# A change to a kernel

A Trainium2 kernel in raw Bass. Each change is traced through the code before it is run; then its result is given, and at the end why.

## The inputs

From the reference program:

~~~python
D_MODEL = 1024
BATCH = 1
SEQ = 1024
DEPTH = 1
DEC_BATCH = 8
DEC_SEQ = 1
PAST_LEN = 4096
PAGE_SIZE = 128
N_GROUPS = 4
W_GRP = D_MODEL // N_GROUPS
HEAD_DIM = 64
H_A = W_GRP // HEAD_DIM
H_C = W_GRP // HEAD_DIM
H_M = 4
HEAD_DIM_M = W_GRP // H_M
G_B = 4
GB_DIM = W_GRP // G_B
CHUNK = 128
QBLK = 128
C_PAIRS = ((128, 1), (512, 4), (2048, 16))
C_WIN = 2048
N_MEM = 256
N_BUCKETS = 32
MAX_DIST = 2048
CONV_W = 3
D_FF = ((8 * D_MODEL // 3 + 127) // 128) * 128
FORGET_BIAS_MEAN = 2.0
EPS = 1e-6
NEG = -1e30
PROJ_WIDTHS = (W_GRP, W_GRP, W_GRP, H_A, W_GRP, W_GRP, W_GRP, W_GRP, W_GRP, W_GRP)
D_IN = sum(PROJ_WIDTHS)
kernel_name = 'hybrid_fox_sgu_dilated_mem_decoder_step'
_drawn_inputs = setup_inputs
def setup_inputs(seed: int = 0) -> dict:
    key = jax.random.key(seed)
    ks = iter(jax.random.split(key, 40))
    def nrm(shape, scale=1.0):
        return scale * jax.random.normal(next(ks), shape, jnp.float32)
    n_pages = PAST_LEN // PAGE_SIZE
    n_used = DEC_BATCH * n_pages
    n_pool = n_used + (n_used + 3) // 4
    cw = min(C_WIN, PAST_LEN)
    page_table = jax.random.permutation(next(ks), n_pool)[:n_used].reshape(DEC_BATCH, n_pages).astype(jnp.int32)
    return {
        'x_prompt': nrm((BATCH, SEQ, D_MODEL)),
        'x_sample': nrm((DEC_BATCH, DEC_SEQ, D_MODEL)),
        'mem_prompt': nrm((BATCH, N_MEM, D_MODEL)),
        'cache_a_k': nrm((DEPTH, n_pool, PAGE_SIZE, H_A, HEAD_DIM)),
        'cache_a_v': nrm((DEPTH, n_pool, PAGE_SIZE, H_A, HEAD_DIM)),
        'cache_a_logf': jax.nn.log_sigmoid(FORGET_BIAS_MEAN + nrm((DEPTH, n_pool, PAGE_SIZE, H_A))),
        'cache_c_k': nrm((DEPTH, DEC_BATCH, cw, H_C, HEAD_DIM)),
        'cache_c_v': nrm((DEPTH, DEC_BATCH, cw, H_C, HEAD_DIM)),
        'cache_mem_k': nrm((DEPTH, DEC_BATCH, N_MEM, H_M, HEAD_DIM_M)),
        'cache_mem_v': nrm((DEPTH, DEC_BATCH, N_MEM, H_M, HEAD_DIM_M)),
        'state_ffn_conv': nrm((DEPTH, DEC_BATCH, CONV_W - 1, 2 * D_FF)),
        'page_table': page_table,
        'norm_mix': 1.0 + nrm((DEPTH, D_MODEL), 0.02),
        'w_in': nrm((DEPTH, D_MODEL, D_IN), D_MODEL ** -0.5),
        'b_forget': FORGET_BIAS_MEAN + nrm((DEPTH, H_A), 0.5),
        'qk_gain': 1.0 + nrm((DEPTH, 6, HEAD_DIM), 0.02),
        'w_spatial': nrm((DEPTH, G_B, CHUNK, CHUNK), CHUNK ** -0.5),
        'b_spatial': 1.0 + nrm((DEPTH, G_B, CHUNK), 0.1),
        'rel_bias': nrm((N_BUCKETS, H_C), 0.1),
        'norm_mem': 1.0 + nrm((DEPTH, D_MODEL), 0.02),
        'w_mem_kv': nrm((DEPTH, D_MODEL, 2 * W_GRP), D_MODEL ** -0.5),
        'norm_out': 1.0 + nrm((DEPTH, D_MODEL), 0.02),
        'w_out': nrm((DEPTH, D_MODEL, D_MODEL), D_MODEL ** -0.5),
        'norm_ffn': 1.0 + nrm((DEPTH, D_MODEL), 0.02),
        'w_up': nrm((DEPTH, D_MODEL, 2 * D_FF), D_MODEL ** -0.5),
        'conv_w': nrm((DEPTH, CONV_W, 2 * D_FF), CONV_W ** -0.5),
        'conv_b': nrm((DEPTH, 2 * D_FF), 0.02),
        'w_down': nrm((DEPTH, D_FF, D_MODEL), D_FF ** -0.5),
    }
def setup_inputs(seed=0):
    import zlib
    import numpy as np
    out = dict(_drawn_inputs(seed))
    spreads = {}
    factors = {'norm_mix': 2.825,
     'norm_mem': 2.837,
     'norm_out': 3.573,
     'norm_ffn': 2.936,
     'conv_b': 5.106}
    for name, (base, spread) in spreads.items():
        noise = np.random.default_rng([zlib.crc32(name.encode()), seed]).standard_normal(out[name].shape)
        drawn = base * np.exp(spread * noise) if base else spread * noise
        out[name] = jnp.asarray(drawn.astype(out[name].dtype))
    for name, factor in factors.items():
        out[name] = (out[name] * factor).astype(out[name].dtype)
    return out
~~~

## The kernel

This version passes the check below. Parts that the changes do not touch are left out, as marked.

~~~python
import math
import numpy as np
import concourse.bass as bass
from concourse import mybir
from concourse.alu_op_type import AluOpType as ALU
from contextlib import ExitStack
P = 128
DM, SEQ, NSAMP, NMEM = 1024, 1024, 8, 256
COLS = NSAMP + SEQ
KC = DM // P
NT = SEQ // P
WG, HD, NH = 256, 64, 4
DFF = 2816
FT = DFF // P
NGRP = FT // 2
PAGES, PSZ, NPOOL = 32, 128, 320
# ... lines 17 to 19 left out
CH = 344
NR = 2 * SEQ - 1 + P - SEQ
BLK = [(0, 512), (512, 260), (772, 512), (1284, 512), (1796, 512)]
ATT, DIL, MEMG = 0, 1, 2
# ... lines 24 to 72 left out
def build(nc, t):
# ... lines 74 to 78 left out
    with ctx:
        base = (nc.sbuf_base + 31) // 32 * 32
        end = 229344
        cur = [base]
        def at(name, shape, dt=f32, off=None):
            size = int(np.prod(shape[1:])) * 4
            size = (size + 31) // 32 * 32
            o = cur[0] if off is None else off
            if off is None:
                cur[0] += size
            assert o + size <= end, (name, o + size - end)
            return nc.alloc_sbuf_tensor_at(name, list(shape), dt, offset=o), o + size
# ... lines 91 to 95 left out
        rstd_off = cur[0]
# ... lines 97 to 107 left out
        cend = cur[0]
        sbase, o = at("sbase", [P, 2 * FT, NSAMP], f32, cfree + 4160)
        assert o <= cend, (o, cend)
        hhi = keep("hhi", [P, KC, COLS], f32r)
        hoff = cur[0] - KC * COLS * 4
        hlo = keep("hlo", [P, KC, COLS], f32r)
# ... lines 114 to 123 left out
        R = cur[0]
# ... lines 125 to 182 left out
        HC = 258
        H2 = 2 * HC
        Q = R
        x2off = end - KC * COLS * 4
        x2 = at("x2", [P, KC, COLS], f32, x2off)[0]
        XP = {0: 0, 3: 1, 4: 2, 1: 3, 5: 4, 6: 5, 2: 6, 7: 7}
# ... lines 189 to 191 left out
        wohi, o5 = at("wohi", [P, 2, KC, P], f32r, att0 + 256); wolo, o5 = at("wolo", [P, 2, KC, P], f32r, o5)
# ... lines 193 to 195 left out
        b11h, o6 = at("b11h", [P, 4, H2], f32r, Q); b11l, o6 = at("b11l", [P, 4, H2], f32r, o6)
        t1h, o6 = at("t1h", [P, 4, H2], f32r, o6); t1l, o6 = at("t1l", [P, 4, H2], f32r, o6)
        b21h, o6 = at("b21h", [P, 4, H2], f32r, o6); b21l, o6 = at("b21l", [P, 4, H2], f32r, o6)
        set0 = o6
# ... lines 200 to 203 left out
        hlr = at("hlr", [P, KC, COLS], f32, hoff + KC * COLS * 4)[0]
        conv0 = o6
        ua, o6 = at("ua", [P, COLS], f32, o6); ug, o6 = at("ug", [P, COLS], f32, o6)
        va, o6 = at("va", [P, COLS], f32, o6); vg, o6 = at("vg", [P, COLS], f32, o6)
        set1 = o6
        uph[1], o6 = at("uph1", [P, 7, 512], f32r, o6); upl[1], o6 = at("upl1", [P, 7, 512], f32r, o6)
        upr.append(at("upr1", [P, 7, 512], f32, o6 - 14336)[0])
        spare = o6
        assert set0 >= o5 and spare + 8192 <= end
        sqx, o5 = at("sqx", [P, COLS], f32, conv0); sacc, o5 = at("sacc", [P, COLS], f32, o5)
        onesf, o5 = at("onesf", [P, P], f32, o5)
        hgl = at("hgl", [P, COLS + H2], f32, set1 - 6208)[0]
        wost1b, o5 = at("wost1b", [P, KC, P], f32, set1 - 6208 + 576)
        assert o5 <= set1
        stT, o5 = at("stT", [P, 2 * FT, 2, NSAMP], f32, set1 + 544)
        assert o5 <= x2off
        p1c, o5 = at("p1c", [P, H2], f32, cfree); u2c, o5 = at("u2c", [P, H2], f32, o5)
        assert o5 <= cfree + 4160
# ... lines 222 to 244 stand in the diff
            return ca[0:rows, a:b]
        def pv(name, rows=P):
            a, b = PR[name]
# ... lines 248 to 262 left out
        scr_x2 = dram("scr_x2", (KC, P, COLS))
        scr_act = dram("scr_act", (FT, P, COLS))
        scr_rs = dram("scr_rs", (COLS,))
        sems = {}
        def S(name):
            if name not in sems:
                sems[name] = ctx.enter_context(nc.semaphore(name))
            return sems[name]
# ... lines 271 to 278 left out
        WID = [w for _, w in BLK] + [512]
        NORM = {0: (0, 8, 0), 3: (0, 8, 2), 4: (256, 4, 4), 5: (0, 4, 5)}
        COPY = {1: (0, 256), 4: (0, 256), 5: (256, 256)}
# ... lines 282 to 292 left out
        def xwhere(i):
            c0, w = ((516, NMEM), (0, 516), (516, 516))[i // 8]
# ... lines 295 to 297 left out
        TOK = [(t["mem"][0:P], P, 9), (t["mem"][P:2 * P], P, 10), (t["x_sample"], NSAMP, 0)] + \
# ... lines 299 to 301 left out
        def xtotal(i):
            return 16 * (i // 7 + 1)
# ... lines 304 to 340 left out
        NKA = NSAMP * PAGES // 4
# ... lines 342 to 345 left out
        def load_pages(sp, pool, seq, group, slot, pages=range(4), dst=ring, sem="ring_ld"):
# ... lines 347 to 361 left out
        NCM = len(cm)
        def cm_load(sp, dst, i, sem, key):
            g, c, b0 = cm[i]
            if g == DIL:
                src = ck_rows(t["cache_c_" + key], c, b0)
                n = CROWS[c]
            else:
                src = t["cache_mem_" + key][0, b0:b0 + 4, c * P:(c + 1) * P].rearrange("b r h e -> r b (h e)")
# ... lines 370 to 375 left out
        VCOL = [slice(0, HD + 1), slice(HD + 1, 2 * HD + 2)]
        DORD = [4, 5, 6, 7, 0, 1, 2, 3]
        S3_, S1_, S2_, S4_, A11_, A12_, A22_ = range(7)
        PROD = [("P1", 0)]
        for p in range(FT):
            PROD += [("P5", p), ("P6", p), ("P2", p), ("P7", p)] + ([("P1", p + 1)] if p + 1 < FT else []) \
                + [("P4", p), ("P3", p)]
        p_no = {x: n + 1 for n, x in enumerate(PROD)}
        NPROD = len(PROD)
# ... lines 385 to 394 stand in the diff
        OCOL = {ATT: 0, DIL: WG, MEMG: 3 * WG}
        ALTERNATE = [7, 0, 6, 1, 5, 2, 4, 3]
        ALTERNATE_0 = [6, 0, 7, 1, 5, 2, 4, 3]
# ... lines 398 to 401 left out
        def prep_piece(H, s):
            if H + 1 >= len(HEADS):
                return None
            return (PREP_TWO if two(H + 1) else PREP_MEM).get(s)
# ... lines 406 to 420 left out
        NVA = NSAMP * PAGES // 4
# ... lines 422 to 434 left out
        for k_ in range(32, NVA):
            v_step[k_] = max(v_step[k_], M0 + 6)
        V_AT = {}
        for k_, g_ in enumerate(v_step):
            V_AT.setdefault(g_, []).append(k_)
        def v_total(k):
# ... lines 441 to 446 stand in the diff
                SET_END[v_step[k_]] = SET_END.get(v_step[k_], []) + [(vset(k_)[0], k_)]
        K_STEP = {1 + 2 * i: NKP + i for i in range(NKA - NKP)}
        GMAX = [(0, 0, 16, 7, 256), (0, 16, 32, 1, 0), (1, 0, 32, 1, 0), (2, 0, 32, 1, 0)]
        TURN_MAX = {3: 0, 33: 1, 46: 2, 57: 3}
        SEND_MAX = {4: 0, 34: 1, 47: 2, 59: 3}
        CMK_AT = {33 + 2 * i + (2 if i >= 6 else 0): i for i in range(NCM)}
        block = ctx.enter_context(nc.Block())
        @block.sync
        def _(sp):
            sp.dma_start(prm_a[:, :], t["prm"][:, 0:PR["gain"][1]]).then_inc(S("prm_ld"), 16)
            def w_load(q):
                b, kc = divmod(q, KC)
                b -= 1
                src = t["w_in"][0, kc * P:(kc + 1) * P, BLK[b][0]:BLK[b][0] + WID[b]] if b >= 0 else \
# ... lines 461 to 464 left out
            def x_load(i):
                c, w, kc, _ = xwhere(i)
# ... lines 467 to 481 left out
            def tok_load(i):
                src, n, _ = TOK[i]
# ... lines 484 to 676 left out
            upL, dnL = t["w_upL"], t["w_down"]
# ... lines 678 to 680 left out
            def raw(p, slot):
# ... lines 682 to 699 left out
            for d in range(KC):
                x2_store(d)
                if d == KC - 1:
                    sp.wait_ge(S("mv_lo"), 12)
                    sums_load(1)
                    plain_load(1)
                if 4 <= d + 3 < KC:
                    sp.wait_ge(S("wo_split"), d + 2)
                    sp.dma_start(wost(d + 3)[:, :, :], t["w_outL"][DORD[d + 3]]).then_inc(S(f"wgt_ld{(d + 3) % 2}"), 16)
# ... lines 709 to 712 left out
            sp.dma_start(rstd_bc[:, :], bass.AP(scr_rs.tensor, scr_rs.offset, [[0, P], [1, COLS]])).then_inc(S("mid_ld"), 16)
            def act_store(p):
                sp.wait_ge(S("gated"), p + 1)
# ... lines 716 to 774 stand in the diff
            def wait(self, name, c):
                if c > self.cur.get(name, 0):
# ... lines 777 to 780 left out
        def wait_zo_free(e, k):
            n = prompt_no[k]
            if n >= 4:
# ... lines 784 to 786 left out
                done = sum(n_out[x[0]] for x in prompt_no if prompt_no[x] % 4 == n % 4 and prompt_no[x] < n and x[0] != 2)
# ... lines 788 to 790 left out
        def OBANK(x, r):
            b0 = (0, 2, 6, 0, 3, 6, 3, 6, 6)[x]
            v = ps[:, b0:b0 + 2, 0:4 * r]
            return v.rearrange("p b (k c) -> p b k c", k=4)
        def ocols(buf, x):
            tt = XT[x]
            c0, r = (0, NSAMP) if tt == "S" else (NSAMP + tt * P, P)
            return buf[:, :, c0:c0 + r].rearrange("p (b k) c -> p b k c", b=2)
        OPART = (slice(0, NSAMP + 3 * P), slice(NSAMP + 3 * P, NSAMP + 6 * P), slice(NSAMP + 6 * P, COLS))
        def U3(par):
            return ps[:, 3 * par:3 * par + 3, 0:CH]
        def c3(ap):
            return ap.rearrange("p (b c) -> p b c", b=3)
        @block.tensor
        def _(pe):
# ... lines 806 to 1151 left out
            def seven(name, p, slot, lhs, rhs, first, before=None):
                for i in range(4):
# ... lines 1154 to 1156 left out
                    for ch in range(2):
                        out = ps[:, 2 * slot + ch, 0:HC]
                        cs = slice(ch * HC, (ch + 1) * HC)
                        hi_, lo_ = uph[p % 2][:, lhs, i * P:(i + 1) * P], upl[p % 2][:, lhs, i * P:(i + 1) * P]
# ... lines 1161 to 1167 left out
            T1 = lambda i: (t1h[:, i, :], t1l[:, i, :])
            V = lambda i: (hhi[:, i, half1], hlo[:, i, half1])
            T3 = lambda i: (hhi[:, i, half2], hlo[:, i, half2])
            B22 = lambda i: (hhi[:, 4 + i, half1], hlo[:, 4 + i, half1])
            T4 = lambda i: (hhi[:, 4 + i, half2], hlo[:, 4 + i, half2])
# ... lines 1173 to 1180 left out
            for p in range(FT):
# ... lines 1182 to 1191 left out
                else:
                    pe.wait_ge(S("x2_add"), KC)
                seven("P2", p, slotW[p], A12_, B21, True, (14, 14, 14, 15) if f0 else None)
                if f0:
                    pe.wait_ge(S("stat"), KC)
                    for c in range(KC + 1):
                        a = slice(c, c + KC * (P - 1) + 1, KC) if c < KC else slice(COLS - P, COLS)
                        m = pe.matmul(ps[:, 6, c:c + 1], sacc[:, a], onesf[:, 0:1], start=True, stop=True)
                    m.then_inc(S("ms_pe"), 1)
                pe.wait_ge(S("copied"), 3 * p + 2)
                seven("P7", p, slotX[p], S3_, T3, False)
                if p + 1 < FT:
                    p1(p + 1)
                pe.wait_ge(S("copied"), 3 * p + 3)
# ... lines 1206 to 1242 stand in the diff
                w = WAT[q // KC]
                act.wait_ge(S(f"stage_ld{q % 4}"), 16 * (q // 4 + 1))
                if q >= NW:
                    act.wait_ge(S("w_used"), q - NW + 1)
                act.activation(whi[:, wslot(q), 0:w], wst[:, q % 4, 0:w], ACT.Copy).then_inc(S("w_hi"), 1)
            def x_hi(i):
                act.wait_ge(xsem(i), xtotal(i))
# ... lines 1250 to 1252 left out
                act.activation(hhi[:, kc, c], xslot(i), ACT.Copy, scale=gain[:, g, kc:kc + 1]).then_inc(S("x_hi"), 1)
            def tok_square(i):
                _, n, c = TOK[i]
# ... lines 1256 to 1524 left out
            def x_high(dst, src):
                act.activation(dst, src, ACT.Copy).then_inc(S("mv_hi"), 1)
# ... lines 1527 to 1620 left out
            def affine_g(p):
                act.wait_ge(S("c_sum"), 5 * p + 3)
# ... lines 1623 to 1626 left out
            def affine_a(p):
                act.wait_ge(S("c_sum"), 5 * p + 5)
                if p:
                    act.wait_ge(S("act_st"), 16 * p)
                tails(ua, p)
                affine(va, ua, p)
# ... lines 1633 to 1687 stand in the diff
            def link(ins):
                chain[0] += 1
                ins.then_inc(S("dve_chain"), 1)
# ... lines 1691 to 2083 left out
                link(dve.tensor_tensor(by_head(prod8[:, 1, :]), by_head(prod8[:, 1, :]), bc(pv("b0", 8)), ALU.add))
# ... lines 2085 to 2228 left out
            def c2(ap):
                return ap.rearrange("p (b c) -> p b c", b=2)
# ... lines 2231 to 2258 left out
            def x_low(dst, src, hi_, high=None):
                lows[0] += 1
                dve.wait_ge(S("mv_hi"), high or lows[0])
                dve.tensor_tensor(dst, src, hi_.bitcast(f32), ALU.subtract).then_inc(S("mv_lo"), 1)
# ... lines 2263 to 2282 left out
                dve.tensor_tensor(raw(S4_), raw(A12_), raw(S2_), ALU.subtract).then_inc(S("s_vec"), 1)
# ... lines 2284 to 2286 left out
                dve.tensor_tensor(upl[p % 2][:, a:b, :], upr[p % 2][:, a:b, :], uph[p % 2][:, a:b, :].bitcast(f32), ALU.subtract).then_inc(S("st_lo"), 1)
# ... lines 2288 to 2356 left out
                dve.tensor_tensor(c2(ua[:, half1]), slot2(slotW[p]), c2(p1c[:, :]), ALU.add).then_inc(S("c_sum"), 1)
            def c22(p):
                dve.wait_ge(S("copied"), 3 * p + 3)
                dve.tensor_tensor(c2(ug[:, half2]), slot2(slotY[p]), c2(ug[:, half2]), ALU.add).then_inc(S("c_sum"), 1)
# ... lines 2361 to 2370 left out
            def c12(p):
                dve.wait_ge(S("p_done"), p_no["P3", p])
                dve.wait_ge(S("copied"), 3 * p + 2)
                dve.tensor_tensor(c2(ua[:, half2]), slot2(slotY[p]), c2(u2c[:, :]), ALU.add).then_inc(S("c_sum"), 1)
                dve.wait_ge(S("c_sum"), 5 * p + 4)
                dve.tensor_tensor(ua[:, :], ua[:, :], rstd_bc[:, :], ALU.mult).then_inc(S("c_sum"), 1)
            def sample(p, u, v, ft, n):
                dve.scalar_tensor_tensor(out=v[:, 0:NSAMP], in0=u[:, 0:NSAMP], scalar=conv[:, 2, ft:ft + 1],
                                         in1=sbase[:, ft, :], op0=ALU.mult, op1=ALU.add).then_inc(S("tap"), 1)
            def taps(p, u, v, ft, n):
                dve.wait_ge(S("aff"), 2 * p + n)
                dve.scalar_tensor_tensor(out=v[:, NSAMP + 1:COLS], in0=u[:, NSAMP:COLS - 1], scalar=conv[:, 1, ft:ft + 1],
                                         in1=v[:, NSAMP + 1:COLS], op0=ALU.mult, op1=ALU.add).then_inc(S("tap"), 1)
                dve.wait_ge(S("tap"), 6 * p + 1 + 2 * n)
                dve.scalar_tensor_tensor(out=v[:, NSAMP + 2:COLS], in0=u[:, NSAMP:COLS - 2], scalar=conv[:, 0, ft:ft + 1],
                                         in1=v[:, NSAMP + 2:COLS], op0=ALU.mult, op1=ALU.add).then_inc(S("tap"), 1)
            def gated(p):
# ... lines 2388 to 2400 stand in the diff
                    dve.wait_ge(S("act_st"), 16 * p)
                sample(p, ua, va, p, 2)
            def sample_g(p):
                dve.wait_ge(S("c_sum"), 5 * p + 3)
                sample(p, ug, vg, FT + p, 1)
            for c in range(FT):
                more = c + 1 < FT
                if c:
                    c12(c - 1)
# ... lines 2410 to 2423 stand in the diff
                if c:
                    gated(c - 1)
                else:
                    dve.wait_ge(S("ms_cp"), 1)
                    dve.reciprocal(rstd_bc[:, 0:KC + 1], rstd_bc[:, 0:KC + 1]).then_inc(S("stat"), 1)
# ... lines 2429 to 2478 stand in the diff
            chain = [1]
            def inverse_rms(out, src, width, done, value):
                r = src.shape[0]
                n = src.shape[1]
                pool.tensor_scalar(out, src, 1.0 / width, EPS, ALU.mult, ALU.add).then_inc(S("pool_chain"), 1)
                chain[0] += 1
                pool.wait_ge(S("pool_chain"), chain[0])
                pool.tensor_tensor(out, out, nhalf[0:r, 0:n], ALU.pow).then_inc(S(done), 1)
# ... lines 2487 to 2551 left out
            def add_sums(p):
                raw = upr[p % 2]
                pool.wait_ge(S("s_raw"), 16 * (p + 1))
                pool.wait_ge(S("w_raw"), 48 * (p + 1))
                if p == 1:
                    pool.wait_ge(S("mv_lo"), 18)
                pool.tensor_tensor(raw[:, S1_, :], raw[:, S3_, :], raw[:, A22_, :], ALU.add).then_inc(S("s_sum"), 1)
                pool.wait_ge(S("s_sum"), 2 * p + 1)
# ... lines 2560 to 2574 stand in the diff
           conv_w, conv_b, w_down):
    import concourse.bacc as bacc
    from concourse.bass_utils import run_bass_kernel_spmd as run
# ... lines 2578 to 2627 left out
~~~

## The check

Each version is built for the chip and then run in the instruction-level simulator with its race detector on. The run must end, and the outputs must be finite and agree with the reference within bounds. A version can fail by a data race, a semaphore race, a deadlock, NaN or inf, wrong values, a read of memory that it has not written, or a refusal by the build. The simulator fills memory that was never written with NaN and refuses most reads of bytes that still belong to an earlier tile.

## Change 1, to the kernel above

~~~diff
--- before.py
+++ after.py
@@ -222,23 +222,33 @@
         t4b = [at(f"t4b{i}", [P, H2], f32, (cfree, cfree + 2080, u10_0 + 4096)[i])[0] for i in range(3)]
         def wost(d):
             return wost0 if d % 2 == 0 else wost1 if d == 1 else wost1b
-        fh = []
-        for n, o5 in ((0, Q), (1, Q + 8256), (2, set0), (3, set0 + 8256), (4, Q + 16512), (5, Q + 24768), (6, Q + 33024),
-                      (7, Q + 41280), (12, set1), (13, set1 + 8256), (14, set1 + 16512), (19, conv0), (20, conv0 + 8256),
-                      (21, base)):
-            h_, o6 = at(f"fh{n}", [P, COLS], f32r, o5)
-            fh.append((n, h_[:, :], at(f"fl{n}", [P, COLS], f32r, o6)[0][:, :], at(f"fr{n}", [P, COLS], f32, o6)[0][:, :]))
-        fh = {n: (h_, l_, r_) for n, h_, l_, r_ in fh}
-        for j in range(KC):
-            fh[8 + j if j < 4 else 11 + j] = (hhi[:, j, :], hlo[:, j, :], hlr[:, j, :])
-        dst2 = [spare, set0 + 16512]
-        dnh, dnl, dnr = [], [], []
-        for n in range(2):
-            h_, o6 = at(f"dnh{n}", [P, 1024], f32r, dst2[n])
-            dnh.append(h_)
-            dnl.append(at(f"dnl{n}", [P, 1024], f32r, o6)[0])
-            dnr.append(at(f"dnr{n}", [P, 1024], f32, o6)[0])
-        yst = at("yst", [P, COLS], f32, base + 8256)[0]
+        HK = FT // 2
+        A0, A1, A2, A3 = hoff, hoff + 4 * 4128, hoff + KC * COLS * 4, hoff + KC * COLS * 4 + 4 * 4128
+        act_off = [Q + 4128 * i for i in range(4)] + [Q + 33024 + 4128 * i for i in range(4)] + \
+            [A0 + 4128 * i for i in range(4)] + [A2 + 4128 * i for i in range(4)] + [A3 + 4128 * i for i in range(4)] + \
+            [A1, A1 + 4128]
+        act_t = [at(f"act{f}", [P, COLS], f32, act_off[f])[0] for f in range(FT)]
+        wa_off = [Q + 16512 + 2048 * k for k in range(8)] + [set1 + 11 * 2048 + 2048 * i for i in range(3)]
+        w_a = [at(f"wa{k}", [P, 512], f32, wa_off[k])[0] for k in range(HK)]
+        w_b = [at(f"wb{k}", [P, 512], f32, set1 + 2048 * k)[0] for k in range(HK)]
+        bh, bl, wh, wl, wr = [], [], [], [], []
+        for n, o5 in enumerate((set0, set0 + 8256, set0 + 16512, spare)):
+            h_, o6 = at(f"bh{n}", [P, H2], f32r, o5)
+            bh.append(h_)
+            h_, o6 = at(f"bl{n}", [P, H2], f32r, o6)
+            bl.append(h_)
+            h_, o6 = at(f"wh{n}", [P, 512], f32r, o6)
+            wh.append(h_)
+            wr.append(at(f"wr{n}", [P, 512], f32, o6)[0])
+            h_, o6 = at(f"wl{n}", [P, 512], f32r, o6)
+            wl.append(h_)
+        xq0, o6 = at("xq0", [P, 4, H2], f32, A1 + 2 * 4128)
+        assert o6 == A2
+        xq1, o6 = at("xq1", [P, 4, H2], f32, conv0)
+        xq2, o6 = at("xq2", [P, 4, H2], f32, o6)
+        assert o6 == set1
+        u_p1, o6 = at("u_p1", [P, 4, H2], f32, rstd_off)
+        assert o6 <= cend
         ps = ctx.enter_context(nc.psum_tensor("ps", [P, 8, 512], f32))
         def cv(name, rows=P):
             a, b = CA[name]
@@ -385,10 +395,46 @@
         slotX, slotY, slotW, slotF = [0], [1], [2], [3]
         for p in range(FT):
             slotX.append(slotF[p]); slotY.append(slotW[p]); slotW.append(slotX[p]); slotF.append(slotY[p])
-        GRAN = [((0, 1), f, f + 4) for f in (0, 4, 8, 12)] + [((d,), 16, FT) for d in (0, 1)] \
-            + [((d,), a, b) for d in range(2, KC) for a, b in ((0, 8), (8, 15), (15, FT))]
-        NG = len(GRAN)
-        g_end = {d: max(n for n in range(NG) if d in GRAN[n][0]) for d in range(KC)}
+        PHASE = ["P1", "P2", "P6", "P7", "P4", "P5", "P3"]
+        NSTEP = len(PHASE) * HK
+        def step_of(phase, k):
+            return PHASE.index(phase) * HK + k
+        def col_half(c):
+            return slice(0, H2) if c == 0 else slice(H2, COLS)
+        def operand(st):
+            ph, k = PHASE[st // HK], st % HK
+            f = k if ph in ("P1", "P6", "P7", "P5") else HK + k
+            return act_t[f][:, col_half(1 if ph in ("P7", "P3") else 0)]
+        def weight(st):
+            ph, k = PHASE[st // HK], st % HK
+            return (w_a[k] if ph in ("P1", "P7") else w_b[k] if ph == "P5" else wr[st % 4])[:, :]
+        RING_NO = {}
+        for ph_ in ("P1", "P2", "P6", "P4", "P3"):
+            for k_ in range(HK):
+                RING_NO[step_of(ph_, k_)] = len(RING_NO)
+        POOL_NO = {}
+        for name_ in ("T3", "T2"):
+            for k_ in range(HK):
+                POOL_NO[name_, k_] = 2 * FT + 2 * k_ + (1 if name_ == "T3" else 2)
+        for name_ in ("x12", "x22"):
+            POOL_NO[name_] = 2 * FT + 2 * HK + (1 if name_ == "x12" else 2)
+        for k_ in range(HK):
+            POOL_NO["T4", k_] = POOL_NO["x22"] + k_ + 1
+        POOL_NO["x21"] = POOL_NO["T4", HK - 1] + 1
+        for k_ in range(HK):
+            POOL_NO["T1", k_] = POOL_NO["x21"] + k_ + 1
+            POOL_NO["S1", k_] = POOL_NO["x21"] + HK + k_ + 1
+        VEC_NO = {}
+        for k_ in range(HK):
+            VEC_NO["S3", k_] = 2 * FT + 2 * k_ + 1
+            VEC_NO["S2", k_] = 2 * FT + 2 * k_ + 2
+            VEC_NO["S2b", k_] = 2 * FT + 2 * HK + k_ + 1
+            VEC_NO["S4", k_] = 2 * FT + 3 * HK + k_ + 1
+        MV0, ST0 = 21, 3 * FT
+        EVICT = ["P2", "P6", "P7", "P4", "P5", "P3"]
+        def xq(mi, ni):
+            return scr_x2[4 * mi:4 * mi + 4, :, col_half(ni)].rearrange("d p c -> p d c")
+        OUT_AT = {"P2": (xq0, 0, 0), "P6": (xq1, 0, 1), "P7": (xq2, 1, 1), "P4": (xq0, 1, 0), "P5": (xq2, 1, 1), "P3": (xq1, 0, 1)}
         XT = [7, 6, 5, 4, 3, 2, 1, 0, "S"]
         SX = {0: 0, 2: 1, 3: 2, 1: 3}
         qdil = oN[:, :, WG:2 * WG]
@@ -441,6 +487,18 @@
             return 16 * (k // 4 + 1)
         def k_total(n):
             return 64 * (n // 4 + 1) if n < NKA else 64 * (NKA // 4) + 16 * ((n - NKA) // 4 + 1)
+        NWL = NKA + NCM
+        def ring_total(n):
+            s4 = n % 4
+            return k_total(max(m for m in range(NWL) if m % 4 == s4)) + 16 * (n // 4 + 1)
+        H2_ORDER = [f for k_ in range(HK) for f in ((k_, HK + k_) if k_ >= 4 else (HK + k_,))]
+        def h2_total(i):
+            s4 = i % 4
+            return xtotal(max(m for m in range(3 * KC) if m % 7 == s4)) + 16 * (i // 4 + 1)
+        def wb_total(k):
+            return 16 * len(range(k % 4, 3 + NT, 4)) + 16 * (k // 4 + 1)
+        def act_total(f):
+            return 16 * (12 + f // 4 + 1)
         SET_END = {}
         for k_ in range(NV):
             if vset(k_)[2]:
@@ -716,59 +774,114 @@
                 if p:
                     sp.wait_ge(S("act_st"), 16 * p)
                 sp.dma_start(scr_act[p], va[:, :]).then_inc(S("act_st"), 16)
-            def down_load(n):
-                dd, fa_, fb_ = GRAN[n]
-                w = len(dd) * P
-                if n >= 2:
-                    sp.wait_ge(S("p_done"), NPROD + n - 1)
-                src = dnL[fa_:fb_, :, dd[0] * P:dd[0] * P + w].rearrange("f p c -> p f c")
-                dst = dnr[n % 2][:, 0:(fb_ - fa_) * w].rearrange("p (f c) -> p f c", c=w)
-                sp.dma_start(dst, src).then_inc(S(f"wgt_ld{n % 2}"), 16)
-            def act_loads(done, p, fs):
-                sp.wait_ge(S("p_done"), p_no[done, p])
-                for f in fs:
-                    sp.wait_ge(S("act_st"), 16 * (f + 1))
-                    if f >= 4:
-                        sp.wait_ge(S(f"stage_ld{f % 4}"), 16 * (12 + f // 4))
-                    sp.dma_start(fh[f][2], scr_act[f]).then_inc(S(f"stage_ld{f % 4}"), 16)
+            def act_load(f, full=False):
+                sp.wait_ge(S("act_st"), 16 * (f + 1))
+                if f >= 4:
+                    sp.wait_ge(S(f"stage_ld{f % 4}"), act_total(f - 4))
+                c = slice(0, COLS if full else H2)
+                sp.dma_start(act_t[f][:, c], scr_act[f, :, c]).then_inc(S(f"stage_ld{f % 4}"), 16)
+            def act_load2(f):
+                i = H2_ORDER.index(f)
+                if i >= 4:
+                    sp.wait_ge(S(f"x_ld{i % 4}"), h2_total(i - 4))
+                if i == 0:
+                    sp.wait_ge(S("act_st"), 16 * (FT - 1))
+                if f == FT - 1:
+                    sp.wait_ge(S("act_st"), 16 * FT)
+                sp.dma_start(act_t[f][:, col_half(1)], scr_act[f, :, col_half(1)]).then_inc(S(f"x_ld{i % 4}"), 16)
+            def down_w(mi, f):
+                return dnL[f, :, 512 * mi:512 * mi + 512]
+            def wa_load(k):
+                if k >= 4:
+                    sp.wait_ge(S(f"ring_ld{k % 4}"), ring_total(k - 4))
+                sp.dma_start(w_a[k][:, :], down_w(0, k)).then_inc(S(f"ring_ld{k % 4}"), 16)
+            def wb_load(k):
+                if k >= 4:
+                    sp.wait_ge(S(f"tok_ld{k % 4}"), wb_total(k - 4))
+                sp.dma_start(w_b[k][:, :], down_w(1, k)).then_inc(S(f"tok_ld{k % 4}"), 16)
+            def ring_load(st):
+                ph, k = PHASE[st // HK], st % HK
+                mi = 1 if ph in ("P6", "P4") else 0
+                n = RING_NO[st]
+                sp.wait_ge(S("p_done"), NPROD + st - 3)
+                sp.dma_start(wr[st % 4][:, :], down_w(mi, HK + k)).then_inc(S(f"ring_ld{n % 4}"), 16)
+            def x_quarter(i, dst, mi, ni):
+                if i:
+                    sp.wait_ge(S("y_ld"), 16 * i)
+                sp.dma_start(dst[:, :, :], xq(mi, ni)).then_inc(S("y_ld"), 16)
+            def y_store(ph, j):
+                buf, mi, ni = OUT_AT[ph]
+                sp.wait_ge(S("x2_add"), KC + 4 * EVICT.index(ph) + j + 1)
+                sp.dma_start(t["o_yT"][:, 4 * mi + j, col_half(ni)], buf[:, j, :]).then_inc(S("y_out"), 16)
             for c in range(FT):
                 if c + 2 < FT:
                     sp.wait_ge(S("p_done"), p_no["P7", c])
                     sums_load(c + 2)
                 if c == 1:
                     sp.wait_ge(S("x2_st"), 16 * KC)
-                    down_load(0)
                 if c:
                     act_store(c - 1)
                 if c + 2 < FT:
                     sp.wait_ge(S("p_done"), p_no["P4", c])
                     plain_load(c + 2)
                 if c == FT - 2:
-                    act_loads("P1", FT - 1, (0, 1))
-                    sp.wait_ge(S("p_done"), p_no["P3", c])
-                    down_load(1)
-                    act_loads("P3", c, (2, 3))
-                    act_loads("P5", FT - 1, (4, 5))
-            act_loads("P2", FT - 1, (6, 7))
-            act_loads("P7", FT - 1, (8, 9, 10, 11))
-            act_loads("P3", FT - 1, range(12, 17))
-            down_load(2)
-            act_loads("P3", FT - 1, (17, 18))
+                    sp.wait_ge(S("p_done"), p_no["P1", FT - 1])
+                    for f in range(4):
+                        act_load(f, True)
+                    sp.wait_ge(S("p_done"), p_no["P5", FT - 1])
+                    for k in range(8):
+                        wa_load(k)
+            sp.wait_ge(S("p_done"), p_no["P2", FT - 1])
+            for f in range(4, 8):
+                act_load(f)
+            sp.wait_ge(S("p_done"), p_no["P7", FT - 1])
+            for f in range(8, 16):
+                act_load(f)
+            sp.wait_ge(S("p_done"), p_no["P3", FT - 1])
+            for k in range(8, HK):
+                wa_load(k)
+            for f in range(16, 21):
+                act_load(f)
+            x_quarter(0, xq0, 0, 0)
             act_store(FT - 1)
-            sp.wait_ge(S("act_st"), 16 * FT)
-            act_loads("P3", FT - 1, (19, 20))
             sp.wait_ge(S("aff"), 2 * FT)
             sp.dma_start(t["o_u10"], u10[:, :, :]).then_inc(S("out"), 16)
+            for f in H2_ORDER[0:8]:
+                act_load2(f)
+            sp.wait_ge(S("act_st"), 16 * FT)
+            act_load(21)
+            for f in H2_ORDER[8:]:
+                act_load2(f)
+            for st in range(HK, NSTEP):
+                ph, k = PHASE[st // HK], st % HK
+                if st in RING_NO:
+                    ring_load(st)
+                if ph == "P2":
+                    if k == 1:
+                        x_quarter(1, xq1, 0, 1)
+                    if k == 3:
+                        x_quarter(2, xq2, 1, 1)
+                    wb_load(k)
+                if st == step_of("P6", 3):
+                    for j in range(4):
+                        y_store("P2", j)
+                if st == step_of("P6", 6):
+                    sp.wait_ge(S("y_out"), 16 * 4)
+                    x_quarter(3, xq0, 1, 0)
+                if st == step_of("P5", 0):
+                    for j in range(4):
+                        y_store("P4", j)
+                if st == step_of("P3", 3):
+                    for j in range(4):
+                        y_store("P5", j)
+            for j in range(3):
+                y_store("P3", j)
+            for ch in range(2):
+                sp.wait_ge(S("x2_add"), KC + 24 + ch)
+                c0 = H2 + ch * HC
+                sp.dma_start(t["o_yT"][:, 3, c0:c0 + HC], xq1[:, 3, ch * HC:(ch + 1) * HC]).then_inc(S("y_out"), 16)
             sp.wait_ge(S("out"), 48)
-            act_loads("P3", FT - 1, (21,))
-            for n in range(3, NG):
-                down_load(n)
-            for ch in range(3):
-                sp.wait_ge(S("x2_add"), 2 * KC + ch)
-                cs = slice(ch * CH, (ch + 1) * CH)
-                sp.dma_start(t["o_yT"][:, KC - 1, cs], yst[:, cs]).then_inc(S("out"), 16)
-            sp.wait_ge(S("out"), 16 * (3 + 3))
-            sp.wait_ge(S("y_out"), 16 * (KC - 1))
+            sp.wait_ge(S("y_out"), 16 * 17)
         class PassTargets:
             def __init__(self, eng):
                 self.eng, self.cur = eng, {}
@@ -1206,37 +1319,34 @@
                 seven("P4", p, slotX[p], A22_, T4, False, (11, 16, 19, 21) if f0 else None)
                 pe.wait_ge(S("c_sum"), 5 * p + 2)
                 seven("P3", p, slotY[p], S4_, B22, False)
-            def down(n, d, f, chs, first, last):
-                dd, fa_, fb_ = GRAN[n]
-                w = len(dd) * P
-                c = (f - fa_) * w + (d - dd[0]) * P
-                hi_, lo_ = dnh[n % 2][:, c:c + P], dnl[n % 2][:, c:c + P]
-                a_hi, a_lo, _ = fh[f]
-                for ch in chs:
-                    out, cs = ps[:, 3 * (d % 2) + ch, 0:CH], slice(ch * CH, (ch + 1) * CH)
-                    pe.matmul(out, hi_, a_hi[:, cs], start=first, stop=False)
-                    pe.matmul(out, hi_, a_lo[:, cs], start=False, stop=False)
-                    m = pe.matmul(out, lo_, a_hi[:, cs], start=False, stop=last)
-                return m
-            pe.wait_ge(S("c_sum"), 5 * (FT - 1) + 1)
-            for n, (dd, fa_, fb_) in enumerate(GRAN):
-                pe.wait_ge(S("st_lo"), 3 * FT + n + 1)
-                if dd[0] >= 2 and fa_ == 0:
-                    pe.wait_ge(S("x2_add"), KC + dd[0] - 1)
-                if n < NG - 1:
-                    for f in range(fa_, fb_):
-                        if n < 5:
-                            pe.wait_ge(S("mv_lo"), 21 + f + 1)
-                        for d in dd:
-                            if n == 0 and f == 0 and d == 1:
-                                pe.wait_ge(S("c_sum"), 5 * (FT - 1) + 4)
-                            m = down(n, d, f, range(3), f == 0, f == FT - 1)
-                    m.then_inc(S("p_done"), 1)
-                else:
-                    for ch in range(3):
-                        for f in range(fa_, fb_):
-                            m = down(n, KC - 1, f, (ch,), False, f == FT - 1)
-                        m.then_inc(S("p_done"), 1)
+            bank_of = [slotF[FT - 1], slotW[FT - 1], slotX[FT - 1], slotY[FT - 1]]
+            def bank_free(ph, j):
+                if ph == "P1":
+                    pe.wait_ge(S("c_sum"), 5 * (FT - 1) + (-1, 1, 3, 4)[j])
+                    return
+                if ph == "P2":
+                    pe.wait_ge(S("copied"), 3 * FT + j + 1)
+                    return
+                pe.wait_ge(S("x2_add"), KC + 4 * (PHASE.index(ph) - 2) + j + 1)
+            FRESH = ("P1", "P6", "P5")
+            for st in range(NSTEP):
+                ph, k = PHASE[st // HK], st % HK
+                n = st % 4
+                pe.wait_ge(S("mv_lo"), MV0 + st + 1)
+                pe.wait_ge(S("st_lo"), ST0 + st + 1)
+                fresh = ph in FRESH
+                for j in range(4):
+                    if k == 0:
+                        bank_free(ph, j)
+                    hi_, lo_ = wh[n][:, j * P:(j + 1) * P], wl[n][:, j * P:(j + 1) * P]
+                    for ch in range(2):
+                        out, cs = ps[:, 2 * bank_of[j] + ch, 0:HC], slice(ch * HC, (ch + 1) * HC)
+                        pe.matmul(out, hi_, bh[n][:, cs], start=(fresh and k == 0), stop=False, skip_group_check=not fresh)
+                        pe.matmul(out, hi_, bl[n][:, cs], start=False, stop=False, skip_group_check=not fresh)
+                        m = pe.matmul(out, lo_, bh[n][:, cs], start=False, stop=(k == HK - 1), skip_group_check=not fresh)
+                        if k == HK - 1 and (j < 3 and ch == 1 or j == 3 and ch == 0 and st == NSTEP - 1):
+                            m.then_inc(S("pair_done"), 1)
+                m.then_inc(S("p_done"), 1)
         @block.scalar
         def _(act):
             def split_hi(q):
@@ -1633,55 +1743,71 @@
             def silu(p):
                 act.wait_ge(S("tap"), 6 * p + 4)
                 act.activation(vg[:, :], vg[:, :], ACT.Silu).then_inc(S("silu"), 1)
-            def act_hi(f):
-                act.wait_ge(S(f"stage_ld{f % 4}"), 16 * (12 + f // 4 + 1))
-                x_high(fh[f][0], fh[f][2])
-            def down_hi(n):
-                dd, fa_, fb_ = GRAN[n]
-                w = (fb_ - fa_) * len(dd) * P
-                act.wait_ge(S(f"wgt_ld{n % 2}"), 16 * (4 + n // 2 + 1))
-                act.activation(dnh[n % 2][:, 0:w], dnr[n % 2][:, 0:w], ACT.Copy).then_inc(S("st_hi"), 1)
+            def b_hi(st):
+                ph, k = PHASE[st // HK], st % HK
+                if st < 3:
+                    act.wait_ge(S("p_done"), p_no["P3", FT - 2])
+                elif st > 3:
+                    act.wait_ge(S("p_done"), NPROD + st - 3)
+                if ph in ("P1", "P2"):
+                    f = k + (HK if ph == "P2" else 0)
+                    act.wait_ge(S(f"stage_ld{f % 4}"), act_total(f))
+                elif ph != "P7" and ph != "P3":
+                    act.wait_ge(S("s_sum"), POOL_NO[{"P6": "T2", "P4": "T4", "P5": "T1"}[ph], k])
+                act.activation(bh[st % 4][:, :], operand(st), ACT.Copy).then_inc(S("mv_hi"), 1)
+            def w_hi(st):
+                ph, k = PHASE[st // HK], st % HK
+                if ph in ("P1", "P2", "P4"):
+                    n = RING_NO[st]
+                    act.wait_ge(S(f"ring_ld{n % 4}"), ring_total(n))
+                elif ph in ("P6", "P3"):
+                    act.wait_ge(S("s_vec"), VEC_NO["S2" if ph == "P6" else "S4", k])
+                elif ph == "P5":
+                    act.wait_ge(S("s_sum"), POOL_NO["S1", k])
+                act.activation(wh[st % 4][:, :], weight(st), ACT.Copy).then_inc(S("st_hi"), 1)
+            def p1_copy(j):
+                act.wait_ge(S("pair_done"), j + 1) if j < 3 else act.wait_ge(S("p_done"), NPROD + HK)
+                b0 = 2 * (slotF, slotW, slotX, slotY)[j][FT - 1]
+                act.activation(u_p1[:, j, :].rearrange("p (b c) -> p b c", b=2), ps[:, b0:b0 + 2, 0:HC], ACT.Copy)\
+                    .then_inc(S("copied"), 1)
             for c in range(FT):
                 more = c + 1 < FT
                 if c:
                     if more:
                         w_plain(c + 1)
                     else:
-                        down_hi(0)
-                        act_hi(0)
+                        b_hi(0)
                     affine_a(c - 1)
                     if more:
                         w_sums(c + 1)
                     else:
-                        act_hi(1)
+                        b_hi(1)
                     u2_copy(c)
                     if more:
                         w_vec(c + 1)
+                    else:
+                        w_hi(0)
+                        w_hi(1)
                     silu(c - 1)
+                    if not more:
+                        b_hi(2)
+                        w_hi(2)
                     u3_copy(c)
                 if more:
                     act.wait_ge(S("p_done"), p_no["P1", c + 1])
                     act.wait_ge(S("c_sum"), 5 * c + 1)
                     copy_out(p1c[:, :], slotX[c + 1])
-                else:
-                    act_hi(2)
-                    act_hi(3)
                 affine_g(c)
-            down_hi(1)
-            act_hi(4)
+            b_hi(3)
+            w_hi(3)
             affine_a(FT - 1)
-            act_hi(5)
             silu(FT - 1)
-            for f in (6, 7, 8, 9):
-                act_hi(f)
-            down_hi(2)
-            for f in (10, 11, 12, 13):
-                act_hi(f)
-            down_hi(3)
-            for f in range(14, FT):
-                act_hi(f)
-            for n in range(4, NG):
-                down_hi(n)
+            for st in range(4, NSTEP):
+                b_hi(st)
+                w_hi(st)
+                if st == HK + 2:
+                    for j in range(4):
+                        p1_copy(j)
         @block.vector
         def _(dve):
             chain = [0]
@@ -2388,13 +2514,54 @@
                 dve.wait_ge(S("silu"), p + 1)
                 dve.wait_ge(S("tap"), 6 * p + 6)
                 dve.tensor_tensor(va[:, :], va[:, :], vg[:, :], ALU.mult).then_inc(S("gated"), 1)
-            def down_low(n):
-                dd, fa_, fb_ = GRAN[n]
-                w = (fb_ - fa_) * len(dd) * P
-                dve.wait_ge(S("st_hi"), 3 * FT + n + 1)
-                dve.tensor_tensor(dnl[n % 2][:, 0:w], dnr[n % 2][:, 0:w], dnh[n % 2][:, 0:w].bitcast(f32), ALU.subtract).then_inc(S("st_lo"), 1)
-            def act_low(f):
-                x_low(fh[f][1], fh[f][2], fh[f][0])
+            def b_lo(st):
+                dve.wait_ge(S("mv_hi"), MV0 + st + 1)
+                dve.tensor_tensor(bl[st % 4][:, :], operand(st), bh[st % 4][:, :].bitcast(f32), ALU.subtract).then_inc(S("mv_lo"), 1)
+            def w_lo(st):
+                ph, k = PHASE[st // HK], st % HK
+                if ph == "P4":
+                    dve.wait_ge(S("s_sum"), POOL_NO["S1", k])
+                    dve.wait_ge(S("s_vec"), VEC_NO["S2b", k])
+                dve.wait_ge(S("st_hi"), ST0 + st + 1)
+                dve.tensor_tensor(wl[st % 4][:, :], weight(st), wh[st % 4][:, :].bitcast(f32), ALU.subtract).then_inc(S("st_lo"), 1)
+            def w_sum(st):
+                ph, k = PHASE[st // HK], st % HK
+                n = RING_NO.get(st)
+                raw = wr[st % 4][:, :]
+                if ph == "P6":
+                    dve.wait_ge(S(f"tok_ld{k % 4}"), wb_total(k))
+                    dve.tensor_tensor(w_a[k][:, :], w_a[k][:, :], w_b[k][:, :], ALU.subtract).then_inc(S("s_vec"), 1)
+                    dve.wait_ge(S(f"ring_ld{n % 4}"), ring_total(n))
+                    dve.wait_ge(S("s_vec"), VEC_NO["S3", k])
+                    dve.tensor_tensor(raw, raw, w_a[k][:, :], ALU.subtract).then_inc(S("s_vec"), 1)
+                if ph == "P4":
+                    dve.wait_ge(S(f"ring_ld{n % 4}"), ring_total(n))
+                    dve.tensor_tensor(w_a[k][:, :], raw, w_a[k][:, :], ALU.subtract).then_inc(S("s_vec"), 1)
+                if ph == "P3":
+                    dve.wait_ge(S(f"ring_ld{n % 4}"), ring_total(n))
+                    dve.wait_ge(S("s_vec"), VEC_NO["S2b", k])
+                    dve.tensor_tensor(raw, raw, w_a[k][:, :], ALU.subtract).then_inc(S("s_vec"), 1)
+            def evict(ph, j):
+                e = EVICT.index(ph)
+                end = (PHASE.index(ph) + 1) * HK
+                dve.wait_ge(S("pair_done"), 3 * (e + 1) + j + 1) if j < 3 else dve.wait_ge(S("p_done"), NPROD + end)
+                buf = OUT_AT[ph][0]
+                if j == 0:
+                    if ph == "P2":
+                        dve.wait_ge(S("y_ld"), 16)
+                    elif ph != "P5" and ph != "P3":
+                        dve.wait_ge(S("s_sum"), POOL_NO[{"P6": "x12", "P7": "x22", "P4": "x21"}[ph]])
+                b0 = 2 * (slotF, slotW, slotX, slotY)[j][FT - 1]
+                if ph == "P3" and j == 3:
+                    dve.wait_ge(S("pair_done"), 3 * 7 + 1)
+                    for ch in range(2):
+                        if ch == 1:
+                            dve.wait_ge(S("p_done"), NPROD + end)
+                        q = buf[:, j, ch * HC:(ch + 1) * HC]
+                        dve.tensor_tensor(q, ps[:, b0 + ch, 0:HC], q, ALU.add).then_inc(S("x2_add"), 1)
+                    return
+                q = c2(buf[:, j, :])
+                dve.tensor_tensor(q, ps[:, b0:b0 + 2, 0:HC], q, ALU.add).then_inc(S("x2_add"), 1)
             def sample_a(p):
                 dve.wait_ge(S("c_sum"), 5 * p + 5)
                 if p:
@@ -2410,14 +2577,12 @@
                     sample_a(c - 1)
                 if more:
                     w_vector(c + 1)
-                else:
-                    down_low(0)
                 if c:
                     taps(c - 1, ug, vg, FT + c - 1, 1)
                 if more:
                     w_low(c + 1, 1, A11_, A22_ + 1)
                 else:
-                    act_low(0)
+                    b_lo(0)
                 if c:
                     taps(c - 1, ua, va, c - 1, 2)
                 c11(c)
@@ -2429,50 +2594,39 @@
                 if more:
                     w_low(c + 1, 2, S3_, S1_ + 1)
                 else:
-                    act_low(1)
+                    b_lo(1)
                 c22(c)
                 if c:
                     c22_scale(c)
                 if more:
                     w_low(c + 1, 3, S2_, S4_ + 1)
                 else:
-                    act_low(2)
-                    act_low(3)
+                    w_lo(0)
+                    w_lo(1)
+                    b_lo(2)
+                    w_lo(2)
                 if c == 0:
                     c22_scale(c)
                 c21(c)
                 sample_g(c)
             c12(FT - 1)
             sample_a(FT - 1)
-            down_low(1)
+            b_lo(3)
+            w_lo(3)
             taps(FT - 1, ug, vg, 2 * FT - 1, 1)
-            act_low(4)
             taps(FT - 1, ua, va, FT - 1, 2)
-            act_low(5)
             gated(FT - 1)
-            for f in (6, 7, 8, 9):
-                act_low(f)
-            down_low(2)
-            for f in (10, 11, 12, 13):
-                act_low(f)
-            down_low(3)
-            for f in range(14, FT):
-                act_low(f)
-            def add_y(d):
-                dve.wait_ge(S("p_done"), NPROD + g_end[d] + 1)
-                dve.wait_ge(S("y_ld"), 16 * (d + 1))
-                dve.tensor_tensor(c3(yst[:, :]), U3(d % 2), c3(yst[:, :]), ALU.add).then_inc(S("x2_add"), 1)
-            for n in range(4, NG):
-                down_low(n)
-                for d in range(KC - 1):
-                    if g_end[d] == n - 2:
-                        add_y(d)
-            for ch in range(3):
-                dve.wait_ge(S("p_done"), NPROD + NG + ch)
-                if ch == 0:
-                    dve.wait_ge(S("y_ld"), 16 * KC)
-                cs = slice(ch * CH, (ch + 1) * CH)
-                dve.tensor_tensor(yst[:, cs], ps[:, 3 + ch, 0:CH], yst[:, cs], ALU.add).then_inc(S("x2_add"), 1)
+            for st in range(4, NSTEP):
+                if st + 1 < NSTEP:
+                    w_sum(st + 1)
+                b_lo(st)
+                w_lo(st)
+                ph = PHASE[(st - 3) // HK]
+                if (st - 3) % HK == HK - 1 and ph in EVICT:
+                    for j in range(4):
+                        evict(ph, j)
+            for j in range(4):
+                evict("P3", j)
         @block.gpsimd
         def _(pool):
             pool.memset(nhalf[:, :], -0.5).then_inc(S("pool_chain"), 1)
@@ -2560,15 +2714,40 @@
                 pool.tensor_tensor(raw[:, S3_, :], raw[:, S3_, :], raw[:, A11_, :], ALU.add).then_inc(S("s_sum"), 1)
             for p in range(FT):
                 add_sums(p)
-            for d in range(KC):
-                if d:
-                    pool.wait_ge(S("x2_add"), KC + d)
-                    pool.dma_start(t["o_yT"][:, d - 1, :], yst[:, :]).then_inc(S("y_out"), 16)
-                    pool.wait_ge(S("y_out"), 16 * d)
+            def summed(out, a, b, op):
+                pool.tensor_tensor(out, a, b, op).then_inc(S("s_sum"), 1)
+            for k in range(HK):
+                top, bottom = act_t[k], act_t[HK + k]
+                if k >= 4:
+                    i = H2_ORDER.index(k)
+                    pool.wait_ge(S(f"x_ld{i % 4}"), h2_total(i))
                 else:
-                    pool.wait_ge(S("x2_st"), 16 * KC)
-                    pool.wait_ge(S("out"), 48)
-                pool.dma_start(yst[:, :], scr_x2[d]).then_inc(S("y_ld"), 16)
+                    pool.wait_ge(S(f"stage_ld{k % 4}"), act_total(k))
+                i = H2_ORDER.index(HK + k)
+                pool.wait_ge(S(f"x_ld{i % 4}"), h2_total(i))
+                summed(top[:, col_half(1)], bottom[:, col_half(1)], top[:, col_half(1)], ALU.subtract)
+                pool.wait_ge(S("mv_lo"), MV0 + step_of("P1", k) + 1)
+                pool.wait_ge(S("s_sum"), POOL_NO["T3", k])
+                summed(top[:, col_half(0)], top[:, col_half(0)], top[:, col_half(1)], ALU.add)
+            for name, i, buf in (("x12", 2, xq1), ("x22", 3, xq2)):
+                pool.wait_ge(S("y_ld"), 16 * i)
+                pool.wait_ge(S("copied"), 3 * FT + 4)
+                summed(buf[:, :, :], buf[:, :, :], u_p1[:, :, :], ALU.add)
+            for k in range(HK):
+                pool.wait_ge(S("mv_lo"), MV0 + step_of("P2", k) + 1)
+                pool.wait_ge(S("s_sum"), POOL_NO["T2", k])
+                summed(act_t[HK + k][:, col_half(0)], act_t[HK + k][:, col_half(0)], act_t[k][:, col_half(0)], ALU.subtract)
+            pool.wait_ge(S("y_ld"), 64)
+            summed(xq0[:, :, :], xq0[:, :, :], u_p1[:, :, :], ALU.add)
+            for k in range(HK):
+                pool.wait_ge(S("mv_lo"), MV0 + step_of("P6", k) + 1)
+                pool.wait_ge(S("s_sum"), POOL_NO["T4", k])
+                summed(act_t[k][:, col_half(0)], act_t[HK + k][:, col_half(1)], act_t[k][:, col_half(0)], ALU.subtract)
+            for k in range(HK):
+                n = RING_NO[step_of("P4", k)]
+                pool.wait_ge(S(f"ring_ld{n % 4}"), ring_total(n))
+                pool.wait_ge(S("s_vec"), VEC_NO["S3", k])
+                summed(w_b[k][:, :], w_b[k][:, :], wr[step_of("P4", k) % 4][:, :], ALU.add)
 def kernel(x_prompt, x_sample, mem_prompt, cache_a_k, cache_a_v, cache_a_logf, cache_c_k, cache_c_v,
            cache_mem_k, cache_mem_v, state_ffn_conv, page_table, norm_mix, w_in, b_forget, qk_gain,
            w_spatial, b_spatial, rel_bias, norm_mem, w_mem_kv, norm_out, w_out, norm_ffn, w_up,
~~~

### Trace

1. Hunks in order.
   - Layout: `fh`, `dnh/dnl/dnr` and `yst` go. `act_t`, `w_a`, `w_b`, `bh/bl/wh/wr/wl`, `xq0..2` and `u_p1` come.
   - Tables: `PHASE`, 77 steps, `RING_NO`, `POOL_NO`, `VEC_NO`, `OUT_AT`.
   - Semaphore totals: `ring_total`, `h2_total`, `wb_total`, `act_total`.
   - Sync: new loads on `stage_ld`, `x_ld`, `tok_ld`, `ring_ld`, `y_ld`; stores on `y_out`; the `out` 48 wait moves to the end.
   - PE: seven phases over four two-bank slots, with `pair_done`.
   - ACT: `b_hi`, `w_hi`, `p1_copy`. DVE: `b_lo`, `w_lo`, `w_sum`, `evict`. Pool: `summed`.

2. Is the algebra right? `w_a` becomes A11-A21 = S3, and the P6 ring tile becomes A22-S3 = S2. Pool forms T3 = B22-B12, then T2 = B11+T3. P4 multiplies A22 by B21-T2, which is -T4. `w_a` becomes A22-S3 = S2 again, the P3 tile is A12-S2 = S4, `w_b` is A21+A22 = S1, and T1 is B22-T2.
   - Bank chains: P1+P2 gives C11. P6, then +P7, then +P4 are evicted over x+P1, x+P1 and x+P1. P5 is added to `xq2` (C22), and P5+P3 to `xq1` (C12). All four outputs match Winograd's form.

3. PSUM flags. `start` is true only at k 0 of P1, P6 and P5, and each chunk has its own bank (`2 * bank_of[j] + ch`). A `first_mm` clears a whole bank per quadrant, per the Trainium skill's PSUM page. One group per bank leaves nothing else to clear, and P2, P7, P4 and P3 find set bits and add.

4. First use of the banks. At p = 21 the slots are X 3, Y 2, W 0, F 1. F is Y of p = 20, read by `c12(20)`, whose add is `c_sum` 5*20+4 = 104 = 5*21-1. W waits 106, X 108, Y 109. The lines of `c21` are left out, but `affine_g` reads complete `ug` after 5p+3, so its PSUM read precedes that value.

5. Eviction counts. `pair_done` gives 1..3 in P1 and 4..6 in P2 (`3 * (e + 1) + j + 1`, e = 0). P3 gives 19..21, and the extra one is 22, which equals `3 * 7 + 1`. `x2_add` for P6 waits KC+1..4 (P2's evictions), and P3 waits KC+17..20 (P5's). The last two stores wait KC+24 and KC+25, which the split j = 3 supplies. `copied` 3*22+1..4 come from `p1_copy`, and P2 waits for them per j. `y_out`: 4+4+4+3+2 = 17, as waited.

6. Operand slots in bytes. H2 is 516, so 2064 rounds to 2080; 2080*2+2048*2 = 8256, the spacing used. `wr` does not advance `o6`, so `wl` lies on `wr`. Does `w_lo` destroy something needed? For P4 it waits for both `S1` (Pool's read) and `S2b`. For the other ring phases only ACT's high part reads the tile, and `st_hi` is waited. The subtraction is in place at the same addresses.
   - Reuse: `b_hi(st)` waits `NPROD + st - 3`, so step st-4 is done; `ring_load` waits the same. Middle trip st 28: value NPROD+25, step 24 done.

7. Old tenants.
   - `act0..3` on b11 are loaded after P1(21). `w_a0..7` on t1 (Q+16512 to Q+32896) after P5(21). `act4..7` on b21 after P2(21).
   - `act8..15` on h planes 0..3 after P7(21). Planes 4..7 (`act16..21`, `xq0`) after P3(21).
   - `w_b` and `w_a8..10` on set 1 after P3(21); the top is set1+28672 = `spare`.
   - `bh0..2` on set 0 wait for P3(20). `bh3` on `spare` follows the `x2_st` wait through `act_st`.
   - `xq1/xq2` cover ua..vg and load at step 12, after `act_st` 352 and `aff` 44.

8. Semaphore totals. `H2_ORDER` has 4+14 = 18 entries. `x_ld` bases are 64, 64, 64, 48 for residues 0..3 of seven. `tok_ld` has 11 older loads over four. Each reuse waits for the load four back, directly or through `p_done`: ring number 11 (st 11) waits NPROD+8, so `w_a[7]` had landed. Ring number 33 (P4,0) follows 29, step 29. So another in-flight DMA on the same semaphore cannot meet a wait meant for one load. The producer lines of the older totals are partly left out.

9. Pool and DVE numbering. `s_sum` starts at 44: T3/T2 take 45..66, x12 67, x22 68, T4 69..79, x21 80, T1 81..91, S1 92..102, in issue order. `s_vec`: P6 45..66, P4 67..77, P3 78..88, in `w_sum` order. `T2` overwrites B11 only after the P1 `mv_lo`; `T4` waits for P2's; `T1` waits for P6's and for T4's read. `b_hi` in P7 has no `s_sum` wait of its own, but P6's wait on T2,k on the same ACT queue covers T3.
   - Is `xq2` read stale at P5's eviction? Its DVE wait on `pair_done` comes from PE, which waited for P4's evictions, later than P7's.

10. Deadlock.
   - DVE st 24 needs ring 25; Sync issues `ring_load(25)` before blocking on P2's stores.
   - Sync at step 55 blocks for P4's evictions, made after DVE st 57; P5 steps need no ring loads.
   - At step 69 the ring load again precedes the block, and P5's eviction follows st 68.
   - DVE's `w_lo(44)` needs S1,0, behind x21, behind `y_ld` 64, issued at step 28.
   - Tail of the loop: `act_store(20)` needs `silu(20)`, behind `w_hi(1)`, whose load is issued at c = 20. No cycle appears.

11. What did the removed waits protect? `out` 48 stood before the writes at `base` to `base + 12384`. Those writes are gone, but `u_p1` now covers `rstd_off` to +8256. Its readers rstd, p1c and u2c are finished: PE step 10 depends on `b_lo(10)`, behind `gated(21)` on DVE. Whether `u10`, still being read by the `o_u10` DMA, lies there is decided by left-out lines; no wait on `out` for 48 precedes `p1_copy`.

12. Space. Only spare+8192 was asserted; the new need is 8256, or 64 bytes more. `spare` rests on R, whose value needs left-out lines, so the total cannot be formed.

13. Weighing. No printed line shows a fault; sums, counts and order agree. The riskiest access is `w_lo` in P4 over `wr`, read also by Pool, closed by `dve.wait_ge(S("s_sum"), POOL_NO["S1", k])`. What stays open is `u_p1` against `u10`, a possible data race, and the 64 bytes. A pass is the forecast.

Verdict before the run: it passes the check (chance of passing: 77 in 100).

### Result

The version passed the check.

## Why change 1 passed

A near version failed with a data race:

~~~text
RaceCondition: Single-core race (core 0)
READ(act10_171) without proper synchronization with prior op WRITE(act10_171) which is Pool instruction #230, but this READ is only synchronized with Pool instructions through #229.
Prior Instruction I-21171 :  PL TensorTensor wait:S[s_sum]>=65 out=[dt.float32@act10_171_set:[[1032, 128], [1, 516]]] in=[dt.float32@act10_171_set:[[1032, 128], [1, 516]], dt.float32@act10_171_set+516:[[1032, 128], [1, 516]]] op=AluOpType.add  update:S[s_sum]++1
[cut]
~~~

From that version to this one:

~~~diff
--- before.py
+++ after.py
@@ -2736,4 +2736,5 @@
             for k in range(HK):
                 pool.wait_ge(S("mv_lo"), MV0 + step_of("P2", k) + 1)
+                pool.wait_ge(S("s_sum"), POOL_NO["T2", k])
                 summed(act_t[HK + k][:, col_half(0)], act_t[HK + k][:, col_half(0)], act_t[k][:, col_half(0)], ALU.subtract)
             pool.wait_ge(S("y_ld"), 64)
~~~

The easiest place to break is Pool's T4 loop. It reads `act_t[k][:, col_half(0)]`, which the T2 sum wrote earlier on the same queue. The line that keeps it right is `pool.wait_ge(S("s_sum"), POOL_NO["T2", k])`, the only line that differs from the near version.

For k = 10, T3 makes `s_sum` 44 + 20 + 1 = 65. T2 waits for 65 and its own completion makes 66. The message names that write: a Pool TensorTensor on `act10`, `wait:S[s_sum]>=65`, `op=AluOpType.add`.

Without the line, T4 waits only for `mv_lo` 21 + 21 + 1 = 43, which follows P2's split and says nothing of T2. The x12 and x22 sums between wait on `y_ld` and `copied`. The last earlier `s_sum` wait, 65, covers T2 for k = 0 to 9 but not the final one. That fits "only synchronized with Pool instructions through #229" and the fault at `act10`. The reader is likely T4 at k = 10, since the message is cut.

The rule, from the message: an earlier place on Pool's queue does not order a read after a write; a completion wait or an explicit drain must. Both operands start at partition 0, so each core reads what it wrote itself; a chip effect of the missing wait is not run.

The trace in hindsight. The pass was forecast on sound counts, and step 9 came closest to the decisive place. Its numbers are right (T2,10 is 66), but of T4 it says only "waits for P2's" and never names its wait on T2,k; step 13 ranked another access as riskiest.

Step 6, "only ACT's high part reads the tile": false, `w_sum` on DVE also reads `wr` in P6 and P3, and `w_lo` reads it too. Step 7, "`xq1/xq2` ... load at step 12": `xq1` loads at step 12, `xq2` at 14.

Steps 4, 8, 11 and 12 rested partly on left-out lines. The pass settles the space doubt of step 12 for the build, and `u_p1` against `u10` for the checker only.

To carry over. When a change adds chained in-place sums on Pool, check that each loop waits for the completion count of the previous loop's last write to its operand, testing the last index first: later waits on the same counter cover the earlier indices.
